# A change to a kernel

A Trainium2 kernel in Tile. Each change is traced through the code before it is run; then its result is given, and at the end why.

## The inputs

From the reference program:

~~~python
D_MODEL = 1024
BATCH = 1
SEQ = 1024
DEPTH = 1
ATT_HEADS = 8
HEAD_DIM = 64
D_ATT = ATT_HEADS * HEAD_DIM
Q_BLOCK = 128
ATT_SCALE = HEAD_DIM ** -0.5
FORGET_BIAS_MEAN = 2.0
D_CONV = 256
CONV_WIDTH = 31
POOL_WINDOWS = (2, 4, 8, 16)
N_POOL = len(POOL_WINDOWS)
POOL_GROUP = 64
D_POOL = N_POOL * POOL_GROUP
D_MIX = D_ATT + D_CONV + D_POOL
D_IN = 3 * D_ATT + ATT_HEADS + 2 * D_CONV + D_POOL
D_FF = 2816
FFN_CONV_WIDTH = 3
EPS = 1e-6
NEG = -1e30
kernel_name = 'hybrid_fox_conformer_pool_block'
_drawn_inputs = setup_inputs
def setup_inputs(seed: int = 0) -> dict:
    key = jax.random.key(seed)
    ks = jax.random.split(key, 20)
    f32 = jnp.float32
    L = DEPTH
    def nrm(k, shape, scale):
        return jax.random.normal(k, shape, f32) * scale
    return {
        'x': nrm(ks[0], (BATCH, SEQ, D_MODEL), 1.0),
        'norm1_g': 1.0 + nrm(ks[1], (L, D_MODEL), 0.02),
        'w_in': nrm(ks[2], (L, D_MODEL, D_IN), D_MODEL ** -0.5),
        'b_f': FORGET_BIAS_MEAN + nrm(ks[3], (L, ATT_HEADS), 0.5),
        'q_norm_g': 1.0 + nrm(ks[4], (L, HEAD_DIM), 0.02),
        'k_norm_g': 1.0 + nrm(ks[5], (L, HEAD_DIM), 0.02),
        'conv_dw_w': nrm(ks[6], (L, CONV_WIDTH, D_CONV), CONV_WIDTH ** -0.5),
        'conv_dw_b': nrm(ks[7], (L, D_CONV), 0.02),
        'conv_ln_g': 1.0 + nrm(ks[8], (L, D_CONV), 0.02),
        'conv_ln_b': nrm(ks[9], (L, D_CONV), 0.02),
        'conv_pw_w': nrm(ks[10], (L, D_CONV, D_CONV), D_CONV ** -0.5),
        'pool_w': nrm(ks[11], (L, N_POOL, POOL_GROUP, POOL_GROUP), POOL_GROUP ** -0.5),
        'pool_scale': 1.0 + nrm(ks[12], (L, D_POOL), 0.1),
        'w_out': nrm(ks[13], (L, D_MIX, D_MODEL), D_MIX ** -0.5),
        'norm2_g': 1.0 + nrm(ks[14], (L, D_MODEL), 0.02),
        'w_up': nrm(ks[15], (L, D_MODEL, 2 * D_FF), D_MODEL ** -0.5),
        'ffn_dw_w': nrm(ks[16], (L, FFN_CONV_WIDTH, 2 * D_FF), FFN_CONV_WIDTH ** -0.5),
        'w_down': nrm(ks[17], (L, D_FF, D_MODEL), D_FF ** -0.5),
    }
def setup_inputs(seed=0):
    import zlib
    import numpy as np
    out = dict(_drawn_inputs(seed))
    spreads = {}
    factors = {'norm1_g': 3.933,
     'q_norm_g': 8.0,
     'k_norm_g': 8.0,
     'conv_dw_b': 4.931,
     'conv_ln_g': 26.554,
     'conv_ln_b': 24.68,
     'norm2_g': 4.339}
    for name, (base, spread) in spreads.items():
        noise = np.random.default_rng([zlib.crc32(name.encode()), seed]).standard_normal(out[name].shape)
        drawn = base * np.exp(spread * noise) if base else spread * noise
        out[name] = __import__('jax').numpy.asarray(drawn.astype(out[name].dtype))
    for name, factor in factors.items():
        out[name] = (out[name] * factor).astype(out[name].dtype)
    return out
~~~

## The kernel

This version passes the check below.

~~~python
from contextlib import ExitStack
import concourse.bass as bass
import concourse.tile as tile
from concourse import mybir
from concourse.masks import make_identity
from concourse._compat import with_exitstack
F32 = mybir.dt.float32
F32R = mybir.dt.float32r
BF16 = mybir.dt.bfloat16
AF = mybir.ActivationFunctionType
ALU = mybir.AluOpType
AX = mybir.AxisListType
PSUM = bass.MemoryType.PSUM
P = 128
S = 1024
D = 1024
NT = S // P
KT = D // P
H = 8
DH = 64
D_IN = 2312
C_V, C_A, C_B, C_P = 1024, 1544, 1800, 2056
D_FF = 2816
NF = D_FF // P
CW = 31
PAD = CW - 1
EPS = 1e-6
BIG = 1e30
PC_G1, PC_CB, PC_LG, PC_LB, PC_PS = 0, 8, 10, 12, 14
PC_QG, PC_KG, PC_DW, PC_FW, PC_BF = 16, 17, 18, 80, 212
PC_N = 220
@with_exitstack
def tile_hybrid_block(ctx: ExitStack, tc: tile.TileContext, x: bass.AP, xT: bass.AP, prm: bass.AP,
                      g2: bass.AP, w_in: bass.AP, conv_pw: bass.AP, pool_w: bass.AP, w_out: bass.AP,
                      w_up: bass.AP, w_down: bass.AP, out: bass.AP):
    nc = tc.nc
    left = dict(side="left")
    right = dict(side="right")
    def split(dst_hi, dst_lo, src, lo=None):
        nc.scalar.copy(out=dst_hi, in_=src)
        (lo or nc.vector).tensor_tensor(out=dst_lo, in0=src, in1=dst_hi.bitcast(F32), op=ALU.subtract)
    def mm3(ps, a_hi, a_lo, b_hi, b_lo, first, last):
        nc.tensor.matmul(ps, a_hi, b_hi, start=first, stop=False)
        nc.tensor.matmul(ps, a_hi, b_lo, start=False, stop=False)
        nc.tensor.matmul(ps, a_lo, b_hi, start=False, stop=last)
    const = ctx.enter_context(tc.tile_pool(name="const", bufs=1, **left))
    mxa = ctx.enter_context(tc.tile_pool(name="mxa", bufs=2, **left))
    s8 = ctx.enter_context(tc.tile_pool(name="s8", bufs=6, **right))
    par = const.tile([P, PC_N], F32, name="par")
    nc.sync.dma_start(out=par, in_=prm)
    def pc(col):
        return par[:, col:col + 1]
    ident = const.tile([P, P], F32, name="ident")
    make_identity(nc, ident)
    sel = const.tile([P, H], F32R, name="sel")
    nc.vector.tensor_tensor(out=sel[0:64], in0=ident[0:64, 0:8], in1=ident[0:64, 32:40], op=ALU.add)
    nc.vector.tensor_tensor(out=sel[64:128], in0=ident[64:128, 64:72], in1=ident[64:128, 96:104], op=ALU.add)
    ident_b = const.tile([P, P], BF16, name="ident_b")
    nc.vector.tensor_copy(out=ident_b, in_=ident)
    mask_b = const.tile([P, P], BF16, name="mask_b")
    nc.gpsimd.memset(mask_b, 0.0)
    nc.gpsimd.affine_select(out=mask_b, in_=mask_b, pattern=[[-1, P]], compare_op=ALU.is_ge, fill=BIG, base=0,
                            channel_multiplier=1)
    nhalf = const.tile([P, H], F32, name="nhalf")
    nc.vector.memset(nhalf, -0.5)
    nqg = const.tile([P, 1], F32, name="nqg")
    nc.vector.scalar_tensor_tensor(out=nqg, in0=pc(PC_QG), scalar=-(DH ** -0.5), in1=pc(PC_KG), op0=ALU.mult,
                                   op1=ALU.mult)
    def rsqrt(dst, ss, n, cols):
        nc.gpsimd.tensor_scalar(out=dst, in0=ss, scalar1=1.0 / n, scalar2=EPS, op0=ALU.mult, op1=ALU.add)
        nc.gpsimd.tensor_tensor(out=dst, in0=dst, in1=nhalf[:, 0:cols], op=ALU.pow)
    cum_ctx = ExitStack()
    cumx = cum_ctx.enter_context(tc.tile_pool(name="cump", bufs=1, **right)).tile([P, 512], F32R, name="cumx")
    rstd = const.tile([P, NT], F32, name="rstd")
    pa = ExitStack()
    hp = pa.enter_context(tc.tile_pool(name="hp", bufs=1, **left))
    wp = pa.enter_context(tc.tile_pool(name="wp", bufs=16, **left))
    tp_ = pa.enter_context(tc.tile_pool(name="tp_", bufs=3, **left))
    pa2 = ExitStack()
    rp = pa2.enter_context(tc.tile_pool(name="rp", bufs=4, **right))
    sp = pa2.enter_context(tc.tile_pool(name="sp", bufs=2, **right))
    pmm = pa.enter_context(tc.tile_pool(name="pmm", bufs=6, space=PSUM))
    ptp = pa.enter_context(tc.tile_pool(name="ptp", bufs=2, space=PSUM))
    def raw(shape, name):
        t = rp.tile([P, 1056], F32, name=name, tag="raw")
        return t[0:shape[0], 0:shape[1]]
    def mmps():
        return pmm.tile([P, 512], F32, name="mm", tag="mm")
    def tpps():
        return ptp.tile([P, 512], F32, name="tp", tag="tp")
    hT = [[hp.tile([P, S], F32R, name=f"h{p}_{k}") for k in range(KT)] for p in "hl"]
    hhi, hlo = hT
    def load_xT(k):
        xr = raw((P, S), "xr")
        if k > 0:
            nc.sync.dma_start(out=xr, in_=xT[k * P:(k + 1) * P, :])
        for half in range(2):
            sl = slice(half * 512, half * 512 + 512)
            if k == 0:
                nc.sync.dma_start(out=xr[:, sl], in_=xT[0:P, sl])
            nc.scalar.activation(out=hhi[k][:, sl], in_=xr[:, sl], func=AF.Copy, scale=pc(PC_G1 + k))
            nc.vector.scalar_tensor_tensor(out=hlo[k][:, sl], in0=xr[:, sl], scalar=pc(PC_G1 + k),
                                           in1=hhi[k][:, sl].bitcast(F32), op0=ALU.mult, op1=ALU.subtract)
    wt = {}
    def load_w(k, c0, widths, lo=None):
        n = sum(widths)
        wr = raw((P, n), "wr")
        nc.sync.dma_start(out=wr, in_=w_in[k * P:(k + 1) * P, c0:c0 + n])
        o = 0
        for w in widths:
            t = wp.tile([P, 2, 264], F32R, name="w", tag="w")
            split(t[:, 0, 0:w], t[:, 1, 0:w], wr[:, o:o + w], lo)
            wt[(c0 + o, k)] = t
            o += w
    mcp = [mxa.tile([P, 4, 512], F32, name=f"mcp{g}", tag="mx") for g in range(2)]
    u = s8.tile([P, 2, 1056], F32, name="u", tag="s8")
    acc = s8.tile([P, 2, 1056], F32, name="acc", tag="s8")
    vv = [s8.tile([P, 2112], F32, name=f"v{i}", tag="s8")[:, 0:2048].rearrange("p (t c) -> p t c", t=NT)
          for i in range(2)]
    rb = s8.tile([P, 2112], F32, name="rb", tag="s8")[:, 0:S]
    put = s8.tile([P, 2, 1056], F32, name="pu", tag="s8")
    xst = [v.rearrange("p t c -> p (t c)")[:, a * D:(a + 1) * D] for v in vv for a in range(2)]
    pd = sp.tile([P, 2, 16], F32, name="pd", bufs=1)
    pw_hl = sp.tile([P, 2, 2, P], F32R, name="pw_hl", bufs=1)
    cw_hl = sp.tile([P, 2, 2, 256], F32R, name="cw_hl", bufs=1)
    fgt = sp.tile([P, NT, H], F32, name="fgt", bufs=1)
    nc.vector.memset(u[:, :, 0:PAD], 0.0)
    feats = [("b", 0), ("a", 0), ("b", 1), ("a", 1), ("p", 0), ("p", 1)]
    c_of = {"a": C_A, "b": C_B, "p": C_P}
    def feat_mm(ps, f, k, half):
        kind, i = f
        t = wt[(c_of[kind], k)]
        sl = slice(half * 512, half * 512 + 512)
        ws = slice(i * P, (i + 1) * P)
        mm3(ps, t[:, 0, ws], t[:, 1, ws], hhi[k][:, sl], hlo[k][:, sl], k == 0, k == KT - 1)
    def feat_evac(pss, f, half):
        kind, i = f
        sl = slice(half * 512, half * 512 + 512)
        if kind == "b":
            ub = u[:, i, PAD + half * 512:PAD + half * 512 + 512]
            nc.vector.tensor_tensor(out=ub, in0=pss, in1=rb[:, sl], op=ALU.mult)
            nc.scalar.activation(out=ub, in_=ub, func=AF.Sigmoid)
        if kind == "a":
            ua = u[:, i, PAD + half * 512:PAD + half * 512 + 512]
            ar = raw((P, 512), "ar")
            nc.vector.tensor_tensor(out=ar, in0=pss, in1=rb[:, sl], op=ALU.mult)
            nc.gpsimd.tensor_tensor(out=ua, in0=ar, in1=ua, op=ALU.mult)
        else:
            nc.vector.tensor_tensor(out=pu[i][:, 16 + half * 512:528 + half * 512], in0=pss, in1=rb[:, sl],
                                    op=ALU.mult)
    def x_stats(t):
        xt = xst[t % 4]
        nc.sync.dma_start(out=xt, in_=x[t * P:(t + 1) * P, :])
        nc.scalar.activation(out=xt, in_=xt, func=AF.Square, accum_out=ssq[:, t:t + 1])
    ones = sp.tile([P, P], F32, name="ones", bufs=1)
    nc.vector.memset(ones, 1.0)
    ssq = sp.tile([P, NT], F32, name="ssq", bufs=1)
    pu = []
    def row_bcast(half):
        ts = slice(half * 4, half * 4 + 4)
        rsqrt(rstd[:, ts], ssq[:, ts], D, 4)
        dg = acc[:, half, 0:512]
        for j in range(4):
            nc.vector.tensor_scalar(out=dg[:, j * P:(j + 1) * P], in0=ident,
                                    scalar1=rstd[:, half * 4 + j:half * 4 + j + 1], scalar2=None, op0=ALU.mult)
        ps = tpps()
        nc.tensor.matmul(ps, ones, dg, start=True, stop=True)
        nc.vector.tensor_copy(out=rb[:, half * 512:half * 512 + 512], in_=ps)
    def pool_work():
        pos = sp.tile([P, 16], F32, name="pos", bufs=1)
        nc.gpsimd.iota(pos, pattern=[[1, 16]], base=1, channel_multiplier=0,
                       allow_small_or_imprecise_dtypes=True)
        invw = sp.tile([P, 2], F32, name="invw", bufs=1)
        for g, w in enumerate((2, 4, 8, 16)):
            rows = slice((g % 2) * 64, (g % 2) * 64 + 64)
            nc.vector.tensor_scalar(out=pd[rows, g // 2, :], in0=pos[rows], scalar1=float(w), scalar2=None,
                                    op0=ALU.min)
            nc.vector.memset(invw[rows, g // 2:g // 2 + 1], 1.0 / w)
        nc.vector.reciprocal(out=pd, in_=pd)
        for i in range(2):
            cur = pu[i]
            for s in range(2 if i == 0 else 4):
                sh = 1 << s
                last = s == (1 if i == 0 else 3)
                nxt = raw((P, 1056), "pn")
                nc.vector.memset(nxt[:, 0:16], 0.0)
                rows = slice(64, P) if last else slice(0, P)
                nc.gpsimd.tensor_tensor(out=nxt[rows, 16:16 + S], in0=cur[rows, 16:16 + S],
                                        in1=cur[rows, 16 - sh:16 - sh + S], op=ALU.add)
                if last:
                    nc.vector.tensor_copy(out=nxt[0:64, 16:16 + S], in_=cur[0:64, 16:16 + S])
                cur = nxt
                yield
            ui = pu[i][:, 16:16 + S]
            m16 = sp.tile([P, 16], F32, name="m16")
            nc.vector.tensor_tensor(out=m16, in0=cur[:, 16:32], in1=pd[:, i, :], op=ALU.mult)
            nc.vector.tensor_tensor(out=m16, in0=m16, in1=ui[:, 0:16], op=ALU.subtract)
            d = raw((P, S), "d")
            nc.vector.scalar_tensor_tensor(out=d, in0=cur[:, 16:16 + S], scalar=invw[:, i:i + 1], in1=ui,
                                           op0=ALU.mult, op1=ALU.subtract)
            nc.vector.tensor_copy(out=d[:, 0:16], in_=m16)
            yield
            for half in range(2):
                dhl = sp.tile([P, 2, 512], F32R, name="dhl", tag="shl")
                split(dhl[:, 0], dhl[:, 1], d[:, half * 512:half * 512 + 512])
                ps = tpps()
                mm3(ps, pw_hl[:, 0, i, :], pw_hl[:, 1, i, :], dhl[:, 0], dhl[:, 1], True, True)
                nc.vector.tensor_scalar(out=mcp[half][:, 2 + i, :], in0=ps, scalar1=pc(PC_PS + i), scalar2=None,
                                        op0=ALU.mult)
                yield
    def taps(c):
        for half in range(2):
            o = half * 512
            a = acc[:, c, o:o + 512]
            nc.vector.tensor_scalar(out=a, in0=u[:, c, o:o + 512], scalar1=pc(PC_DW + c * CW),
                                    scalar2=pc(PC_CB + c), op0=ALU.mult, op1=ALU.add)
            yield
            for j in range(1, CW):
                nc.vector.scalar_tensor_tensor(out=a, in0=u[:, c, o + j:o + j + 512],
                                               scalar=pc(PC_DW + c * CW + j), in1=a, op0=ALU.mult, op1=ALU.add)
                yield
    def conv_tail(half):
        o = half * 512
        yt = raw((P, S), "y").rearrange("p (t c) -> p t c", t=4)
        for t in range(4):
            ps = tpps()
            for c in range(2):
                nc.tensor.transpose(out=ps[:, c * P:(c + 1) * P], in_=acc[:, c, o + t * P:o + (t + 1) * P],
                                    identity=ident)
            st = sp.tile([P, 6], F32, name="st")
            nc.vector.bn_stats(out=st, in_=ps[:, 0:256])
            mv = sp.tile([P, 2], F32, name="mv")
            nc.vector.bn_aggr(out=mv, in_=st)
            rs = sp.tile([P, 1], F32, name="rs")
            rsqrt(rs, mv[:, 1:2], 1.0, 1)
            nc.vector.tensor_scalar(out=yt[:, t, :], in0=ps[:, 0:256], scalar1=mv[:, 0:1], scalar2=rs, op0=ALU.subtract,
                                    op1=ALU.mult)
            yield
        shl = []
        for c in range(2):
            ps = tpps()
            for t in range(4):
                nc.tensor.transpose(out=ps[:, t * P:(t + 1) * P], in_=yt[:, t, c * P:(c + 1) * P], identity=ident)
            sf = raw((P, 512), "sf")
            nc.scalar.activation(out=sf, in_=ps, func=AF.Silu, scale=pc(PC_LG + c), bias=pc(PC_LB + c))
            s_ = sp.tile([P, 2, 512], F32R, name="s_", tag="shl")
            split(s_[:, 0], s_[:, 1], sf)
            shl.append(s_)
            yield
        for n in range(2):
            ps = tpps()
            for c in range(2):
                mm3(ps, cw_hl[:, 0, c, n * P:(n + 1) * P], cw_hl[:, 1, c, n * P:(n + 1) * P],
                    shl[c][:, 0], shl[c][:, 1], c == 0, c == 1)
            nc.vector.tensor_copy(out=mcp[half][:, n, :], in_=ps)
            yield
    def side_work():
        yield from taps(0)
        yield from taps(1)
        yield from conv_tail(0)
        yield from conv_tail(1)
        yield from pool_work()
    bg = side_work()
    def step(n):
        for _ in range(n):
            next(bg, None)
    early, late = feats[:2], feats[2:]
    fps = {(f, half): mmps() for f in early for half in range(2)}
    for k in range(KT):
        load_w(k, C_A, (256, 256))
        load_xT(k)
        for f in early:
            for half in range(2):
                feat_mm(fps[f, half], f, k, half)
    for t in range(NT):
        x_stats(t)
    for k in range(KT):
        load_w(k, C_P, (256,), nc.gpsimd)
    pu += [put[:, i, :] for i in range(2)]
    for i in range(2):
        nc.vector.memset(pu[i][:, 0:16], 0.0)
    for half in range(2):
        row_bcast(half)
    for f in early:
        for half in range(2):
            feat_evac(fps[f, half], f, half)
    for f in late:
        for half in range(2):
            ps = mmps()
            for k in range(KT):
                feat_mm(ps, f, k, half)
            feat_evac(ps, f, half)
            step(7)
    cwr = raw((P, 512), "cwr").rearrange("p (c n) -> p c n", c=2)
    nc.sync.dma_start(out=cwr, in_=conv_pw.rearrange("(c p) n -> p c n", p=P))
    split(cw_hl[:, 0], cw_hl[:, 1], cwr)
    pwr = raw((P, 256), "pwr").rearrange("p (c n) -> p c n", c=2)
    nc.vector.memset(pwr, 0.0)
    for g in range(4):
        ps_ = slice((g % 2) * 64, (g % 2) * 64 + 64)
        nc.sync.dma_start(out=pwr[ps_, g // 2, (g % 2) * 64:(g % 2) * 64 + 64], in_=pool_w[g])
    split(pw_hl[:, 0], pw_hl[:, 1], pwr)
    tok_chunks = [(C_V, 256), (C_V + 256, 264), (0, 256), (512, 256), (256, 256), (768, 256)]
    qk = {}
    def tok_mm(c0, w, t):
        ps = mmps()
        ts = slice(t * P, (t + 1) * P)
        for k in range(KT):
            w_ = wt[(c0, k)]
            mm3(ps[:, 0:w], hhi[k][:, ts], hlo[k][:, ts], w_[:, 0, 0:w], w_[:, 1, 0:w], k == 0, k == KT - 1)
        return ps
    def gate_cumsum():
        fz = sp.tile([P, NT * H], F32, name="fz", bufs=1)
        z = fgt.rearrange("p t h -> p (t h)")
        nc.vector.scalar_tensor_tensor(out=fz, in0=z, scalar=-1.0, in1=z, op0=ALU.mult, op1=ALU.max)
        nc.scalar.activation(out=fz, in_=fz, func=AF.Exp, scale=-1.0)
        nc.vector.tensor_scalar(out=fz, in0=fz, scalar1=1.0, scalar2=None, op0=ALU.add)
        nc.scalar.activation(out=fz, in_=fz, func=AF.Ln)
        nc.vector.scalar_tensor_tensor(out=fz, in0=z, scalar=0.0, in1=fz, op0=ALU.min, op1=ALU.subtract)
        lf = raw((H, S), "lf")
        for half in range(2):
            ps = tpps()
            for j in range(4):
                t = half * 4 + j
                nc.tensor.transpose(out=ps[0:H, j * P:(j + 1) * P], in_=fz[:, t * H:(t + 1) * H], identity=ident)
            nc.vector.tensor_copy(out=lf[:, half * 512:half * 512 + 512], in_=ps[0:H, :])
        cum = raw((H, S), "cum")
        nc.vector.tensor_tensor_scan(out=cum, data0=lf, data1=lf, initial=0.0, op0=ALU.add, op1=ALU.min)
        nc.vector.memset(cumx.bitcast(F32), 0.0)
        ch = raw((H, S), "ch")
        nc.vector.tensor_copy(out=ch.bitcast(F32R), in_=cum)
        for half in range(2):
            sl, r = slice(half * 512, half * 512 + 512), half * 64
            nc.vector.tensor_copy(out=cumx[r:r + H], in_=ch[:, sl])
            nc.vector.tensor_tensor(out=cumx[r + 32:r + 32 + H], in0=cum[:, sl], in1=ch[:, sl], op=ALU.subtract)
    qkT = {}
    qkp_ctx = ExitStack()
    def move(dst, src):
        nc.sync.dma_start(out=dst.bitcast(F32), in_=src.bitcast(F32))
    def prep_pair(pr, bank):
        ch, off = pr // 2, (pr % 2) * P
        te, to = [[qkp.tile([P, S], F32R, name=n, tag=n) for n in ("qT", "kh", "kl")] for _ in range(2)]
        qkT[2 * pr], qkT[2 * pr + 1] = te, to
        a, b = slice(0, 64), slice(64, 128)
        for src in range(2):
            for half in range(2):
                ps = bank()
                sl = slice(half * 512, half * 512 + 512)
                for j in range(4):
                    nc.tensor.transpose(out=ps[:, j * P:(j + 1) * P],
                                        in_=qk[src, ch][:, half * 4 + j, off:off + P], identity=ident)
                if src == 0:
                    hi, ho = te[0][:, sl], to[0][:, sl]
                    lo = qkl.tile([P, 512], F32R, name="ql")
                    nc.scalar.activation(out=hi, in_=ps, func=AF.Copy, scale=nqg)
                    nc.vector.scalar_tensor_tensor(out=lo, in0=ps, scalar=nqg, in1=hi.bitcast(F32), op0=ALU.mult,
                                                   op1=ALU.subtract)
                    move(ho[b], hi[b])
                    move(ho[a], lo[b])
                    move(hi[b], lo[a])
                else:
                    hi, lo = te[1][:, sl], te[2][:, sl]
                    split(hi, lo, ps)
                    for e in (1, 2):
                        te_, to_ = te[e][:, sl], to[e][:, sl]
                        move(to_[b], te_[b])
                        move(to_[a], te_[b])
                        move(te_[b], te_[a])
                yield
    for k in range(KT):
        load_w(k, C_V, (256, 264), nc.gpsimd)
    for ci, (c0, w) in enumerate(tok_chunks):
        if ci >= 2:
            dst = s8.tile([P, 2112], F32, name="qk", tag="s8")[:, 0:2048].rearrange("p (t c) -> p t c", t=NT)
            qk[ci % 2, (ci - 2) // 2] = dst
        if ci == 4:
            for _ in bg:
                pass
            pa2.close()
            qkl = qkp_ctx.enter_context(tc.tile_pool(name="qkl", bufs=1, **right))
            qkp = qkp_ctx.enter_context(tc.tile_pool(name="qkp", bufs=3, **right))
            bg = prep_pair(0, tpps)
        for t in range(NT):
            ps = tok_mm(c0, w, t)
            if ci + 2 < len(tok_chunks):
                load_w(t, tok_chunks[ci + 2][0], (256,), nc.gpsimd)
            if ci < 2:
                nc.scalar.activation(out=vv[ci][:, t, :], in_=ps[:, 0:256], func=AF.Copy, scale=rstd[:, t:t + 1])
                if ci == 1:
                    nc.vector.scalar_tensor_tensor(out=fgt[:, t, :], in0=ps[:, 256:264],
                                                   scalar=rstd[:, t:t + 1],
                                                   in1=par[:, PC_BF:PC_BF + H], op0=ALU.mult, op1=ALU.add)
                step(3)
            else:
                sq = tp_.tile([P, DH], F32, name="sq")
                ss = tp_.tile([P, 4], F32, name="ss")
                for e in range(4):
                    nc.scalar.activation(out=sq, in_=ps[:, e * DH:(e + 1) * DH], func=AF.Square,
                                         scale=rstd[:, t:t + 1], accum_out=ss[:, e:e + 1])
                rsqrt(ss, ss, DH, 4)
                nc.gpsimd.tensor_scalar(out=ss, in0=ss, scalar1=rstd[:, t:t + 1], scalar2=None, op0=ALU.mult)
                nc.vector.tensor_tensor(out=dst[:, t, :].rearrange("p (h d) -> p h d", d=DH),
                                        in0=ps[:, 0:256].rearrange("p (h d) -> p h d", d=DH),
                                        in1=ss[:, :, None].broadcast_to([P, 4, DH]), op=ALU.mult)
                step(3 if ci < 4 else 1)
        if ci == 1:
            gate_cumsum()
    for _ in bg:
        pass
    pa.close()
    mxb = ctx.enter_context(tc.tile_pool(name="mxb", bufs=4, **left))
    matt = [mxb.tile([P, 4, 512], F32, name=f"matt{g}", tag="mx") for g in range(2)]
    pb = ExitStack()
    bp = pb.enter_context(tc.tile_pool(name="bp", bufs=2, **left))
    psS = pb.enter_context(tc.tile_pool(name="psS", bufs=2, space=PSUM))
    psT = pb.enter_context(tc.tile_pool(name="psT", bufs=2, space=PSUM))
    psX = pb.enter_context(tc.tile_pool(name="psX", bufs=2, space=PSUM))
    psF = pb.enter_context(tc.tile_pool(name="psF", bufs=2, space=PSUM))
    def xbank():
        return psX.tile([P, 512], F32, name="px", tag="px")
    def fbank():
        return psF.tile([P, 512], F32, name="f", tag="f")
    hd = {}
    def prep_head(h):
        vhl = bp.tile([P, NT, P], F32R, name="vhl")
        src = vv[h // 4][:, :, (h % 4) * DH:(h % 4) * DH + DH]
        split(vhl[:, :, 0:DH], vhl[:, :, DH:P], src, nc.gpsimd)
        ck = bp.tile([P, S], F32, name="ck")
        for half in range(2):
            ps = fbank()
            sl, hr = slice(half * 512, half * 512 + 512), slice(half * 64, half * 64 + 64)
            nc.tensor.matmul(ps, sel[hr, h:h + 1].broadcast_to([64, P]), cumx[hr], start=True, stop=True)
            nc.scalar.copy(out=ck[:, sl], in_=ps)
        hd[h] = (vhl, ck)
    pr_t = {}
    def scores(h, g):
        qT, kh, kl = qkT[h]
        vhl, ck = hd[h]
        for i in (2 * g, 2 * g + 1):
            n = (i + 1) * P
            pt = bp.tile([P, S], F32, name="p", bufs=6)
            m = bp.tile([P, 2], F32, name="m", bufs=6)
            init = 3e38
            for c0 in range(0, n, 512):
                c1 = min(n, c0 + 512)
                ps = psS.tile([P, 512], F32, name="s", tag="s")
                for b, part in enumerate((kh, kl)):
                    nc.tensor.matmul(ps[:, 0:c1 - c0], qT[:, i * P:(i + 1) * P], part[:, c0:c1], start=b == 0,
                                     stop=b == 1 and c1 < n)
                if c1 == n:
                    nc.tensor.matmul(ps[:, n - P - c0:n - c0], ident_b, mask_b, start=False, stop=True)
                mc = m[:, c0 // 512:c0 // 512 + 1]
                nc.vector.tensor_tensor_reduce(out=pt[:, c0:c1], in0=ps[:, 0:c1 - c0], in1=ck[:, c0:c1], scale=1.0,
                                               scalar=init, op0=ALU.add, op1=ALU.min, accum_out=mc)
                init = mc
            l = bp.tile([P, 2], F32, name="l", bufs=6)
            nc.scalar.activation(out=pt[:, 0:n], in_=pt[:, 0:n], func=AF.Exp, scale=-1.0, bias=init,
                                 accum_out=l[:, 0:1])
            nc.vector.reciprocal(out=l[:, 1:2], in_=l[:, 0:1])
            nc.gpsimd.tensor_tensor(out=pt[:, 0:n], in0=pt[:, 0:n], in1=l[:, 1:2].broadcast_to([P, n]), op=ALU.mult)
            pr_t[h, i] = pt
    def values(h, g):
        vhl, ck = hd[h]
        p0, p1 = pr_t[h, 2 * g], pr_t[h, 2 * g + 1]
        po = xbank()
        for jj in range(g + 1):
            ps = psT.tile([P, 512], F32, name="t", tag="t")
            j0, j1 = 2 * jj, 2 * jj + 1
            srcs = [(p0, j0), (p1, j0), (p1, j1)] if jj == g else [(p0, j0), (p1, j0), (p0, j1), (p1, j1)]
            for a, (p, j) in enumerate(srcs):
                nc.tensor.transpose(out=ps[:, a * P:(a + 1) * P], in_=p[:, j * P:(j + 1) * P], identity=ident)
            n = len(srcs) * P
            pt = bp.tile([P, 2, 512], F32R, name="pt", bufs=4)
            split(pt[:, 0, 0:n], pt[:, 1, 0:n], ps[:, 0:n])
            c = 512 - n if jj == g else 0
            for b in range(2):
                if jj == 0 and b == 1:
                    pt0 = pt
                else:
                    nc.tensor.matmul(po[:, 0:256], vhl[:, j0, :], pt[:, b, 0:256], start=jj + b == 0, stop=False)
                nc.tensor.matmul(po[:, c:256], vhl[:, j1, :], pt[:, b, 256:n], start=False, stop=False)
        nc.tensor.matmul(po[:, 0:256], vhl[:, 0, :], pt0[:, 1, 0:256], start=False, stop=True)
        r = slice((h % 2) * 64, (h % 2) * 64 + 64)
        tmp = bp.tile([P, 256], F32, name="at")
        nc.scalar.copy(out=tmp[r, :], in_=po[64:128, 0:256])
        o = (g % 2) * 256
        nc.vector.tensor_tensor(out=matt[g // 2][r, h // 2, o:o + 256], in0=po[0:64, 0:256], in1=tmp[r, :], op=ALU.add)
    x2 = [None] * 4
    wo = {}
    def load_wo(half, k0, pool, bufs=2):
        sl = slice(half * 512, half * 512 + 512)
        for a in range(2):
            t = s8.tile([P, 2112], F32R, name="wo", tag="s8")[:, 0:2048].rearrange("p (k a n) -> p k a n", k=2, a=2)
            for b in range(2):
                k = k0 + 2 * a + b
                wr = pool.tile([P, 512], F32, name="wor", bufs=bufs)
                nc.sync.dma_start(out=wr, in_=w_out[k * P:(k + 1) * P, sl])
                split(t[:, b, 0], t[:, b, 1], wr, nc.gpsimd)
                wo[k, half] = t[:, b]
    def x2_slice(t, half):
        return x2[t // 2][:, (t % 2) * D + half * 512:(t % 2) * D + half * 512 + 512]
    def mix_mm(ps, m, half, k0):
        for n in range(4):
            w = wo[k0 + n, half]
            mm3(ps, m[:, 0, n, :], m[:, 1, n, :], w[:, 0], w[:, 1], n == 0, n == 3)
    def mix_out(g, half):
        for t in range(4 * g, 4 * g + 4):
            m = bp.tile([P, 2, 4, P], F32R, name="ms", bufs=1)
            o = (t % 4) * P
            split(m[:, 0], m[:, 1], mcp[g][:, :, o:o + P], nc.gpsimd)
            xr = bp.tile([P, 512], F32, name="wor")
            sl = slice(half * 512, half * 512 + 512)
            nc.sync.dma_start(out=xr, in_=x[t * P:(t + 1) * P, sl])
            ps = fbank()
            mix_mm(ps, m, half, 4)
            nc.vector.tensor_tensor(out=x2_slice(t, half), in0=ps, in1=xr, op=ALU.add)
            yield
    def mix_work():
        x2[0] = mxb.tile([P, 2048], F32, name="x2", tag="mx")
        x2[1] = mxb.tile([P, 2048], F32, name="x2", tag="mx")
        load_wo(0, 4, bp)
        yield from mix_out(0, 0)
        while not prep_done[0]:
            yield
        load_wo(1, 4, bp)
        yield from mix_out(0, 1)
        x2[2] = mxa.tile([P, 2048], F32, name="x2", tag="mx")
        x2[3] = s8.tile([P, 2112], F32, name="x2s", tag="s8")[:, 0:2048]
        yield from mix_out(1, 0)
        load_wo(0, 0, bp)
        yield from mix_out(1, 1)
    prep_done = [False]
    fill = mix_work()
    stages = [(h, g) for h in range(H) for g in (3, 0, 2, 1)]
    LOOK = 2
    prep_head(0)
    for st in stages[:LOOK]:
        scores(*st)
    pp = None
    for n, (h, g) in enumerate(stages):
        if n % 4 == 0 and h + 1 < H:
            prep_head(h + 1)
        if n + LOOK < len(stages):
            scores(*stages[n + LOOK])
        if n % 8 == 1 and h + 2 < H:
            pp = prep_pair(h // 2 + 1, fbank)
        if pp is not None:
            next(pp, None)
            prep_done[0] |= h == 5 and n % 8 == 7
        values(h, g)
        if n >= 4 and (n % 2 == 0 or prep_done[0]):
            next(fill, None)
    for _ in fill:
        pass
    pb.close()
    qkp_ctx.close()
    cum_ctx.close()
    hp2 = ctx.enter_context(tc.tile_pool(name="hp2", bufs=1, **left))
    h2hi = hp2.tile([P, KT, S], F32R, name="h2hi")
    h2lo = hp2.tile([P, KT, S], F32R, name="h2lo")
    pcx = ExitStack()
    cp = pcx.enter_context(tc.tile_pool(name="cp", bufs=2, **left))
    psU = ctx.enter_context(tc.tile_pool(name="psU", bufs=2, space=PSUM))
    psC = pcx.enter_context(tc.tile_pool(name="psC", bufs=2, space=PSUM))
    psD = pcx.enter_context(tc.tile_pool(name="psD", bufs=2, space=PSUM))
    g2b = cp.tile([P, D], F32, name="g2b", bufs=1)
    nc.sync.dma_start(out=g2b, in_=g2)
    ms = {}
    def mix_att(t, half):
        g, o = t // 4, (t % 4) * P
        if half == 0:
            ms[t] = cp.tile([P, 2, 4, P], F32R, name="ms", bufs=4)
            split(ms[t][:, 0], ms[t][:, 1], matt[g][:, :, o:o + P])
        ps = psC.tile([P, 512], F32, name="c", tag="c")
        mix_mm(ps, ms[t], half, 0)
        xs = x2_slice(t, half)
        nc.vector.tensor_tensor(out=xs, in0=ps, in1=xs, op=ALU.add)
    SKEW = 2
    load_wo(1, 0, cp, 4)
    for t in range(SKEW):
        mix_att(t, 0)
    for t in range(NT):
        mix_att(t, 1)
        if t + SKEW < NT:
            mix_att(t + SKEW, 0)
        xh = cp.tile([P, D], F32, name="xh")
        xs = x2[t // 2][:, (t % 2) * D:(t % 2) * D + D]
        ss = cp.tile([P, 1], F32, name="ss2")
        nc.scalar.activation(out=xh, in_=xs, func=AF.Square, accum_out=ss)
        rsqrt(ss, ss, D, 1)
        nc.vector.scalar_tensor_tensor(out=xh, in0=xs, scalar=ss, in1=g2b, op0=ALU.mult, op1=ALU.mult)
        for q in range(2):
            ps = psD.tile([P, 512], F32, name="d", tag="d")
            for j in range(4):
                nc.tensor.transpose(out=ps[:, j * P:(j + 1) * P], in_=xh[:, (q * 4 + j) * P:(q * 4 + j + 1) * P],
                                    identity=ident)
            ks, ts = slice(q * 4, q * 4 + 4), slice(t * P, (t + 1) * P)
            split(h2hi[:, ks, ts], h2lo[:, ks, ts], ps.rearrange("p (k n) -> p k n", k=4))
    pcx.close()
    ep = ctx.enter_context(tc.tile_pool(name="ep", bufs=3, **left))
    psY = ctx.enter_context(tc.tile_pool(name="psY", bufs=4, space=PSUM))
    wu, wd, gg = {}, {}, {}
    def load_up(f):
        r = mxb.tile([P, 2, KT, P], F32, name="wur", tag="mx")
        nc.sync.dma_start(out=r[:, 0], in_=w_up[f])
        nc.sync.dma_start(out=r[:, 1], in_=w_up[NF + f])
        for e in range(2):
            t = s8.tile([P, 2112], F32R, name="wu", tag="s8")[:, 0:2048].rearrange("p (a k n) -> p a k n", a=2, k=KT)
            split(t[:, 0], t[:, 1], r[:, e])
            wu[e, f] = t
    def load_down(f):
        dr = ep.tile([P, D], F32, name="wdr", bufs=1)
        nc.sync.dma_start(out=dr, in_=w_down[f * P:(f + 1) * P, :])
        t = s8.tile([P, 2112], F32R, name="wd", tag="s8")[:, 0:2048].rearrange("p (a n) -> p a n", a=2)
        split(t[:, 0], t[:, 1], dr)
        wd[f] = t
    def up(f):
        a = []
        for e in range(2):
            ps = psU.tile([P, S], F32, name="u", tag="u")
            t = wu[e, f]
            for half in range(2):
                sl = slice(half * 512, half * 512 + 512)
                for k in range(KT):
                    mm3(ps[:, sl], t[:, 0, k, :], t[:, 1, k, :], h2hi[:, k, sl], h2lo[:, k, sl], k == 0, k == KT - 1)
            w0 = PC_FW + (e * NF + f) * 3
            ac = ep.tile([P, S], F32, name="ac", bufs=2)
            nc.scalar.activation(out=ac, in_=ps, func=AF.Copy, scale=pc(w0 + 2))
            nc.vector.scalar_tensor_tensor(out=ac[:, 1:S], in0=ps[:, 0:S - 1], scalar=pc(w0 + 1), in1=ac[:, 1:S],
                                           op0=ALU.mult, op1=ALU.add)
            nc.vector.scalar_tensor_tensor(out=ac[:, 2:S], in0=ps[:, 0:S - 2], scalar=pc(w0), in1=ac[:, 2:S],
                                           op0=ALU.mult, op1=ALU.add)
            if e == 0:
                nc.scalar.activation(out=ac, in_=ac, func=AF.Silu)
            a.append(ac)
        nc.gpsimd.tensor_tensor(out=a[1], in0=a[1], in1=a[0], op=ALU.mult)
        gt = ep.tile([P, 2, S], F32R, name="gt", bufs=4)
        split(gt[:, 0], gt[:, 1], a[1])
        gg[f] = gt
    def down(fs, last):
        for t in range(NT):
            ts = slice(t * P, (t + 1) * P)
            for half in range(2):
                sl = slice(half * 512, half * 512 + 512)
                ps = psY.tile([P, 512], F32, name="y", tag="y")
                for n, f in enumerate(fs):
                    mm3(ps, gg[f][:, 0, ts], gg[f][:, 1, ts], wd[f][:, 0, sl], wd[f][:, 1, sl], n == 0,
                        n == len(fs) - 1)
                xs = x2_slice(t, half)
                with tc.high_priority():
                    nc.vector.tensor_tensor(out=xs, in0=xs, in1=ps, op=ALU.add)
                if last:
                    nc.sync.dma_start(out=out[ts, sl], in_=xs)
    load_up(0)
    for f in range(NF):
        if f + 1 < NF:
            load_up(f + 1)
        up(f)
        if f >= 2:
            load_down(f - 2)
        if f >= 3 and f % 2 == 1:
            down((f - 3, f - 2), False)
    load_down(NF - 2)
    load_down(NF - 1)
    down((NF - 2, NF - 1), True)
_INS = ["x", "xT", "prm", "g2", "w_in", "conv_pw", "pool_w", "w_out", "w_up", "w_down"]
_OUTS = [((1024, 1024), "float32")]
def _layout(i):
    import numpy as np
    def cols(a):
        return np.asarray(a).reshape(-1, P).T
    x = np.asarray(i["x"])[0]
    prm = np.concatenate([
        cols(i["norm1_g"][0]), cols(i["conv_dw_b"][0]), cols(i["conv_ln_g"][0]), cols(i["conv_ln_b"][0]),
        cols(i["pool_scale"][0]),
        cols(np.tile(np.asarray(i["q_norm_g"][0]), 2)), cols(np.tile(np.asarray(i["k_norm_g"][0]), 2)),
        np.asarray(i["conv_dw_w"][0]).reshape(CW, 2, P).transpose(2, 1, 0).reshape(P, 2 * CW),
        np.asarray(i["ffn_dw_w"][0]).reshape(3, 2 * NF, P).transpose(2, 1, 0).reshape(P, 6 * NF),
        np.tile(np.asarray(i["b_f"][0])[None], (P, 1)),
    ], axis=1)
    return {
        "x": x,
        "xT": x.T,
        "prm": prm,
        "g2": np.tile(np.asarray(i["norm2_g"][0])[None], (P, 1)),
        "w_in": np.asarray(i["w_in"])[0],
        "conv_pw": np.asarray(i["conv_pw_w"])[0],
        "pool_w": np.asarray(i["pool_w"])[0],
        "w_out": np.asarray(i["w_out"])[0],
        "w_up": np.asarray(i["w_up"])[0].reshape(KT, P, 2 * NF, P).transpose(2, 1, 0, 3),
        "w_down": np.asarray(i["w_down"])[0],
    }
def kernel(**inputs):
    import numpy as _np
    import concourse.bacc as _bacc
    import concourse.tile as _tile
    from concourse import mybir as _mybir
    from concourse.bass_utils import run_bass_kernel_spmd as _run
    laid = _layout(inputs)
    nc = _bacc.Bacc("TRN2", target_bir_lowering=False, num_devices=1)
    arrays, args = {}, []
    for name in _INS:
        a = _np.ascontiguousarray(laid[name])
        arrays[f"in_{name}_dram"] = a
        args.append(nc.dram_tensor(f"in_{name}_dram", a.shape, _mybir.dt.from_np(a.dtype), kind="ExternalInput").ap())
    for i, (shape, dtype) in enumerate(_OUTS):
        dt = _mybir.dt.from_np(_np.dtype(dtype))
        args.append(nc.dram_tensor(f"out_{i}_dram", shape, dt, kind="ExternalOutput").ap())
    with _tile.TileContext(nc, schedule_with_timeline_sim=True) as tc:
        tile_hybrid_block(tc, *args)
    r = _run(nc, [arrays], core_ids=[0])
    got = tuple(r.results[0][f"out_{i}_dram"] for i in range(len(_OUTS)))
    return got[0].reshape(1, S, D)
~~~

## The check

Each version is built for the chip and then run in the instruction-level simulator with its race detector on. The run must end, and the outputs must be finite and agree with the reference within bounds. A version can fail by a data race, a semaphore race, a deadlock, NaN or inf, wrong values, a read of memory that it has not written, or a refusal by the build. The simulator fills memory that was never written with NaN and refuses most reads of bytes that still belong to an earlier tile. Tile gives a tile its slot at its first write; tiles of one tag take their slots in the order in which the code first writes them, while other ready work may be reordered; a deadlock over slots is found when the kernel is built.

## Change 1, to the kernel above

~~~diff
--- before.py
+++ after.py
@@ -52,9 +52,8 @@
         return par[:, col:col + 1]
     ident = const.tile([P, P], F32, name="ident")
     make_identity(nc, ident)
-    sel = const.tile([P, H], F32R, name="sel")
-    nc.vector.tensor_tensor(out=sel[0:64], in0=ident[0:64, 0:8], in1=ident[0:64, 32:40], op=ALU.add)
-    nc.vector.tensor_tensor(out=sel[64:128], in0=ident[64:128, 64:72], in1=ident[64:128, 96:104], op=ALU.add)
+    sel = const.tile([64, H], F32R, name="sel")
+    nc.vector.tensor_tensor(out=sel, in0=ident[0:64, 0:8], in1=ident[0:64, 32:40], op=ALU.add)
     ident_b = const.tile([P, P], BF16, name="ident_b")
     nc.vector.tensor_copy(out=ident_b, in_=ident)
     mask_b = const.tile([P, P], BF16, name="mask_b")
@@ -64,22 +63,23 @@
     nhalf = const.tile([P, H], F32, name="nhalf")
     nc.vector.memset(nhalf, -0.5)
     nqg = const.tile([P, 1], F32, name="nqg")
-    nc.vector.scalar_tensor_tensor(out=nqg, in0=pc(PC_QG), scalar=-(DH ** -0.5), in1=pc(PC_KG), op0=ALU.mult,
-                                   op1=ALU.mult)
+    nc.vector.tensor_scalar(out=nqg, in0=pc(PC_QG), scalar1=-(DH ** -0.5), scalar2=None, op0=ALU.mult)
     def rsqrt(dst, ss, n, cols):
         nc.gpsimd.tensor_scalar(out=dst, in0=ss, scalar1=1.0 / n, scalar2=EPS, op0=ALU.mult, op1=ALU.add)
         nc.gpsimd.tensor_tensor(out=dst, in0=dst, in1=nhalf[:, 0:cols], op=ALU.pow)
     cum_ctx = ExitStack()
-    cumx = cum_ctx.enter_context(tc.tile_pool(name="cump", bufs=1, **right)).tile([P, 512], F32R, name="cumx")
+    cumx = cum_ctx.enter_context(tc.tile_pool(name="cump", bufs=1, **right)).tile([64, S], F32R, name="cumx")
     rstd = const.tile([P, NT], F32, name="rstd")
     pa = ExitStack()
     hp = pa.enter_context(tc.tile_pool(name="hp", bufs=1, **left))
     wp = pa.enter_context(tc.tile_pool(name="wp", bufs=16, **left))
     tp_ = pa.enter_context(tc.tile_pool(name="tp_", bufs=3, **left))
     pa2 = ExitStack()
-    rp = pa2.enter_context(tc.tile_pool(name="rp", bufs=4, **right))
+    rp = pa2.enter_context(tc.tile_pool(name="rp", bufs=5, **right))
     sp = pa2.enter_context(tc.tile_pool(name="sp", bufs=2, **right))
-    pmm = pa.enter_context(tc.tile_pool(name="pmm", bufs=6, space=PSUM))
+    psS_ctx = ExitStack()
+    psS = psS_ctx.enter_context(tc.tile_pool(name="psS", bufs=2, space=PSUM))
+    pmm = pa.enter_context(tc.tile_pool(name="pmm", bufs=4, space=PSUM))
     ptp = pa.enter_context(tc.tile_pool(name="ptp", bufs=2, space=PSUM))
     def raw(shape, name):
         t = rp.tile([P, 1056], F32, name=name, tag="raw")
@@ -185,7 +185,7 @@
                 nxt = raw((P, 1056), "pn")
                 nc.vector.memset(nxt[:, 0:16], 0.0)
                 rows = slice(64, P) if last else slice(0, P)
-                nc.gpsimd.tensor_tensor(out=nxt[rows, 16:16 + S], in0=cur[rows, 16:16 + S],
+                nc.vector.tensor_tensor(out=nxt[rows, 16:16 + S], in0=cur[rows, 16:16 + S],
                                         in1=cur[rows, 16 - sh:16 - sh + S], op=ALU.add)
                 if last:
                     nc.vector.tensor_copy(out=nxt[0:64, 16:16 + S], in_=cur[0:64, 16:16 + S])
@@ -265,7 +265,8 @@
         for _ in range(n):
             next(bg, None)
     early, late = feats[:2], feats[2:]
-    fps = {(f, half): mmps() for f in early for half in range(2)}
+    fps = {(f, half): mmps() if f[0] == "a" else psS.tile([P, 512], F32, name="s", tag="s")
+           for f in early for half in range(2)}
     for k in range(KT):
         load_w(k, C_A, (256, 256))
         load_xT(k)
@@ -327,21 +328,17 @@
         cum = raw((H, S), "cum")
         nc.vector.tensor_tensor_scan(out=cum, data0=lf, data1=lf, initial=0.0, op0=ALU.add, op1=ALU.min)
         nc.vector.memset(cumx.bitcast(F32), 0.0)
-        ch = raw((H, S), "ch")
-        nc.vector.tensor_copy(out=ch.bitcast(F32R), in_=cum)
-        for half in range(2):
-            sl, r = slice(half * 512, half * 512 + 512), half * 64
-            nc.vector.tensor_copy(out=cumx[r:r + H], in_=ch[:, sl])
-            nc.vector.tensor_tensor(out=cumx[r + 32:r + 32 + H], in0=cum[:, sl], in1=ch[:, sl], op=ALU.subtract)
+        nc.vector.tensor_copy(out=cumx[0:H], in_=cum)
+        nc.vector.tensor_tensor(out=cumx[32:32 + H], in0=cum, in1=cumx[0:H].bitcast(F32), op=ALU.subtract)
     qkT = {}
     qkp_ctx = ExitStack()
-    def move(dst, src):
-        nc.sync.dma_start(out=dst.bitcast(F32), in_=src.bitcast(F32))
+    rows = [slice(0, 64), slice(64, 128)]
     def prep_pair(pr, bank):
         ch, off = pr // 2, (pr % 2) * P
-        te, to = [[qkp.tile([P, S], F32R, name=n, tag=n) for n in ("qT", "kh", "kl")] for _ in range(2)]
-        qkT[2 * pr], qkT[2 * pr + 1] = te, to
-        a, b = slice(0, 64), slice(64, 128)
+        tl = []
+        for e in range(2):
+            tl.append([qkp.tile([P, S], F32R, name=n, tag=n) for n in ("qT", "kh", "kl")])
+            qkT[2 * pr + e] = tl[e]
         for src in range(2):
             for half in range(2):
                 ps = bank()
@@ -349,23 +346,17 @@
                 for j in range(4):
                     nc.tensor.transpose(out=ps[:, j * P:(j + 1) * P],
                                         in_=qk[src, ch][:, half * 4 + j, off:off + P], identity=ident)
-                if src == 0:
-                    hi, ho = te[0][:, sl], to[0][:, sl]
-                    lo = qkl.tile([P, 512], F32R, name="ql")
-                    nc.scalar.activation(out=hi, in_=ps, func=AF.Copy, scale=nqg)
-                    nc.vector.scalar_tensor_tensor(out=lo, in0=ps, scalar=nqg, in1=hi.bitcast(F32), op0=ALU.mult,
-                                                   op1=ALU.subtract)
-                    move(ho[b], hi[b])
-                    move(ho[a], lo[b])
-                    move(hi[b], lo[a])
-                else:
-                    hi, lo = te[1][:, sl], te[2][:, sl]
-                    split(hi, lo, ps)
-                    for e in (1, 2):
-                        te_, to_ = te[e][:, sl], to[e][:, sl]
-                        move(to_[b], te_[b])
-                        move(to_[a], te_[b])
-                        move(te_[b], te_[a])
+                for e in range(2):
+                    r, o = rows[e], rows[1 - e]
+                    qT, kh, kl = tl[e]
+                    hi, lo, gain = (qT, qT, nqg[r]) if src == 0 else (kh, kl, par[r, PC_KG:PC_KG + 1])
+                    ro = o if src == 0 else r
+                    nc.scalar.activation(out=hi[r, sl], in_=ps[r, :], func=AF.Copy, scale=gain)
+                    nc.vector.scalar_tensor_tensor(out=lo[ro, sl], in0=ps[r, :], scalar=gain,
+                                                   in1=hi[r, sl].bitcast(F32), op0=ALU.mult, op1=ALU.subtract)
+                    if src == 1:
+                        for t in (kh, kl):
+                            nc.sync.dma_start(out=t[o, sl].bitcast(F32), in_=t[r, sl].bitcast(F32))
                 yield
     for k in range(KT):
         load_w(k, C_V, (256, 264), nc.gpsimd)
@@ -377,7 +368,6 @@
             for _ in bg:
                 pass
             pa2.close()
-            qkl = qkp_ctx.enter_context(tc.tile_pool(name="qkl", bufs=1, **right))
             qkp = qkp_ctx.enter_context(tc.tile_pool(name="qkp", bufs=3, **right))
             bg = prep_pair(0, tpps)
         for t in range(NT):
@@ -412,9 +402,8 @@
     matt = [mxb.tile([P, 4, 512], F32, name=f"matt{g}", tag="mx") for g in range(2)]
     pb = ExitStack()
     bp = pb.enter_context(tc.tile_pool(name="bp", bufs=2, **left))
-    psS = pb.enter_context(tc.tile_pool(name="psS", bufs=2, space=PSUM))
-    psT = pb.enter_context(tc.tile_pool(name="psT", bufs=2, space=PSUM))
-    psX = pb.enter_context(tc.tile_pool(name="psX", bufs=2, space=PSUM))
+    psT = pb.enter_context(tc.tile_pool(name="psT", bufs=3, space=PSUM))
+    psX = pb.enter_context(tc.tile_pool(name="psX", bufs=1, space=PSUM))
     psF = pb.enter_context(tc.tile_pool(name="psF", bufs=2, space=PSUM))
     def xbank():
         return psX.tile([P, 512], F32, name="px", tag="px")
@@ -428,8 +417,8 @@
         ck = bp.tile([P, S], F32, name="ck")
         for half in range(2):
             ps = fbank()
-            sl, hr = slice(half * 512, half * 512 + 512), slice(half * 64, half * 64 + 64)
-            nc.tensor.matmul(ps, sel[hr, h:h + 1].broadcast_to([64, P]), cumx[hr], start=True, stop=True)
+            sl = slice(half * 512, half * 512 + 512)
+            nc.tensor.matmul(ps, sel[:, h:h + 1].broadcast_to([64, P]), cumx[:, sl], start=True, stop=True)
             nc.scalar.copy(out=ck[:, sl], in_=ps)
         hd[h] = (vhl, ck)
     pr_t = {}
@@ -438,8 +427,8 @@
         vhl, ck = hd[h]
         for i in (2 * g, 2 * g + 1):
             n = (i + 1) * P
-            pt = bp.tile([P, S], F32, name="p", bufs=6)
-            m = bp.tile([P, 2], F32, name="m", bufs=6)
+            pt = bp.tile([P, 256 * (g + 1)], F32, name=f"p{g}", bufs=2)
+            m = bp.tile([P, 2], F32, name="m", bufs=8)
             init = 3e38
             for c0 in range(0, n, 512):
                 c1 = min(n, c0 + 512)
@@ -453,7 +442,7 @@
                 nc.vector.tensor_tensor_reduce(out=pt[:, c0:c1], in0=ps[:, 0:c1 - c0], in1=ck[:, c0:c1], scale=1.0,
                                                scalar=init, op0=ALU.add, op1=ALU.min, accum_out=mc)
                 init = mc
-            l = bp.tile([P, 2], F32, name="l", bufs=6)
+            l = bp.tile([P, 2], F32, name="l", bufs=8)
             nc.scalar.activation(out=pt[:, 0:n], in_=pt[:, 0:n], func=AF.Exp, scale=-1.0, bias=init,
                                  accum_out=l[:, 0:1])
             nc.vector.reciprocal(out=l[:, 1:2], in_=l[:, 0:1])
@@ -532,7 +521,7 @@
     prep_done = [False]
     fill = mix_work()
     stages = [(h, g) for h in range(H) for g in (3, 0, 2, 1)]
-    LOOK = 2
+    LOOK = 3
     prep_head(0)
     for st in stages[:LOOK]:
         scores(*st)
@@ -553,6 +542,7 @@
     for _ in fill:
         pass
     pb.close()
+    psS_ctx.close()
     qkp_ctx.close()
     cum_ctx.close()
     hp2 = ctx.enter_context(tc.tile_pool(name="hp2", bufs=1, **left))
~~~

### Trace

1. The hunks in the diff's order.
- `sel` becomes `[64, H]`, written by one add.
- `nqg` keeps only the q gain times -1/8.
- `cumx` becomes `[64, S]`; `rp` gets 5 buffers; `psS` (2 banks) opens before `pmm`, which shrinks to 4.
- The pool-window add moves from GpSimd to VectorE.
- The early "b" accumulators move into `psS`.
- `gate_cumsum` writes `cumx` in two instructions after the memset and drops `ch`.
- `prep_pair` writes each head's halves directly; `qkl` and `move` go.
- `psT` gets 3 banks and `psX` 1. `prep_head` takes column slices of `cumx`.
- Score tiles become `p{g}`, 2 buffers of 256(g+1) columns; `m` and `l` get 8 buffers.
- `LOOK` is 3; `psS_ctx.close()` follows `pb.close()`.

2. Does the decay broadcast still give the cumulative sum? `sel` row p, column h is 1 for p = h and p = 32+h. `cumx` is zeroed over 64 rows; rows 0-7 get rounded `cum`, and rows 32-39 get `cum` minus `cumx[0:H]`. The matmul contracts 64 rows into a `[128, 512]` bank and yields hi + lo of head h. Every row read was written by the memset. The subtract has both inputs at partition 0 and its output at 32, and its rows do not overlap those it reads. This one closes.

3. PSUM banks. Phase one: `psS` 2 + `pmm` 4 + `ptp` 2 = 8. `pa.close()` removes the upper two pools; then `psS` 2 + `psT` 3 + `psX` 1 + `psF` 2 = 8. After `pb.close()` and `psS_ctx.close()`: `psU` 2 x 2 banks + `psC` 2 + `psD` 2 = 8. The stack order is last in, first out throughout. Early tiles: two "b" in `psS`, two "a" in `pmm`; late feats use one bank at a time.

4. SBUF in the first phase, in bytes per partition, padded to 32. Left: const 2048 (par 896, ident 512, sel 32, `ident_b` and `mask_b` 512, three small 96), `mxa` 16384, `hp` 65536, `wp` 16 x 2112 = 33792, `tp_` 864; total 118624. Right: `s8` 6 x 8448 = 50688, `cump` 4096, `rp` 5 x 4224 = 21120, and `sp`. `sp`: pd 128, pw_hl 2048, cw_hl 4096, fgt 256, ones 512, ssq 32, pos 64, invw 32, m16 128, shl 8192, st/mv/rs 192, fz 256; total 15936. The right side is 91840 and the sum 210464. The Trainium skill's SBUF page gives about 208 KiB usable, so about 2,400 bytes remain.

5. Later phases. After `pa2.close()` the right side is 50688 + 4096 + `qkp` 36864 = 91648, with the left at 118624: 210272. Before the change `cump` held 2048 and `qkl` 2048, the same sum, so the first phase's sum exceeds this accepted one by only 192 bytes. In attention, `bp` holds vhl 8192, ck 8192, p 2 x (1024+2048+3072+4096) = 20480, m and l 512, wor 4096, pt 16384, at 2048, ms 4096: 64000. Left 2048 + 16384 + 32768 + 64000 = 115200; with 91648 the total is 206848. It fits.

6. Does `prep_pair` fill all 128 rows of each tile? For e = 0, src = 0: ACT writes `qT[0:64]`, and VectorE writes the remainder to `qT[64:128]`. For src = 1: `kh[0:64]` and `kl[0:64]` are computed and DMAs copy each to rows 64-127. Contraction gives (qhi + qlo)·kh, then (qhi + qlo)·kl. For e = 1 the halves are mirrored consistently. Both halves of the columns are covered by `sl`. The gains multiply to -(1/8)·qg·kg, since k now carries `par[r, PC_KG]`; the layout tiles both gains twice over 128 rows. The values match.

7. Operand legality there: in0 is PSUM at partition 0 or 64, the scalar and in1 are SBUF at the same start, and the output starts at the other half. There is one PSUM tensor input and one SBUF tensor input, so the VectorE page's cross-quadrant rule for two SBUF tensor inputs does not apply. Outputs are SBUF, and the DMA copies SBUF to SBUF. The moved pool add has two SBUF inputs both starting at 0 or both at 64, so that hazard does not arise either. `rows` in `pool_work` is local and does not clash with the new list.

8. Do the lookahead and the pair preparation meet in the right order? Pair 1 starts at n = 1; its four bodies run at n = 1, 2, 3, 4. Stage 8, the first of head 2, is scored at n = 5. Pair 2 runs at 9 to 12 and stage 16 is scored at 13; pair 3 at 17 to 20, stage 24 at 21. Each piece precedes its reader by one trip. `prep_head(1)` is at n = 0 and stage 4 at n = 1; `prep_head(7)` is at 24 and stage 28 at 25.

9. Can slots deadlock? `qkp` has 3 per tag: heads 0, 1, 2 take three, and head 3 needs head 0's. Head 0's last scores (stage 3) are issued at n = 0, before pair 1. Head 5 needs head 2's, whose last scores are issued at n = 8, before n = 9. While e = 1 waits, the pair holds an `fbank`, but those scores need only `psS`, `ck` and `p` tiles. Their releases come earlier in the program.

10. Do two `p{g}` slots suffice with four stages outstanding? At trip n stages n to n+3 are live, four distinct g. Stage n+4 reuses g only at trip n+1, after `values` of n. The widest write is n = (2g+2)·128 = 256(g+1), exactly the tile. `values` reads `p0` only up to block 2g, which was written. `vhl` and `ck` with two slots: `prep_head(h+1)` at 4h follows the values of head h-1.

11. `psX` with one bank: the next `po` waits for the copy and add of the previous one, which need nothing from the later stage. `raw` gains a buffer and loses a user (`ch`), so pressure falls. The `gate_cumsum` readers and writers are VectorE instructions whose dependences Tile orders.

12. No fault was found. The riskiest new access is the score read of head 2's `kh` and `kl` at n = 5. The trip count closes it: the fourth body ran at n = 4, with Tile's dependence on the DMA copies. The space margin of about 2,400 bytes in the first phase is the next concern. The forecast is a pass.

Verdict before the run: it passes the check (chance of passing: 87 in 100).

### Result

The version passed the check.

## Why change 1 passed

A near version read memory that it had not written, or went out of bounds:

~~~text
RuntimeError: Attempt to read data for sbuf tensor kh_3149 (id: 365) accessed memory that's potentially conflicting with
  - dhl_2264 (line 204, id: 274)
~~~

From that version to this one (the hunks that bear on the fault; 11 others are left out):

~~~diff
--- before.py
+++ after.py
@@ -533,5 +522,5 @@
     fill = mix_work()
     stages = [(h, g) for h in range(H) for g in (3, 0, 2, 1)]
-    LOOK = 4
+    LOOK = 3
     prep_head(0)
     for st in stages[:LOOK]:
~~~

The tightest place is the order inside the stage loop: `scores(*stages[n + LOOK])` stands before `next(pp, None)`. Pair 1 is created at n = 1, and its four bodies run at n = 1, 2, 3 and 4. The fourth writes columns 512 to 1023 of `kh` and `kl`.

Stage 8 is (2, 3), the first of head 2. For i = 6 it reads `part[:, c0:c1]` at 0:512 and then 512:896. With `LOOK = 3` it is issued at n = 5, one trip after the last write. Pairs 2 and 3 repeat this: bodies at 9-12 and 17-20, scores at 13 and 21.

The near version had `LOOK = 4`. There stage 8 is issued at n = 4, ahead of the fourth body, so the second half of `kh` has no writer yet. Head 2 takes the third `kh` slot, never used before, so its bytes still belonged to `dhl`, a tile of the closed `sp` pool; the message names that pair of tensors. It does not name the reading instruction; the `scores` matmul at columns 512:896 is likely.

The rule, from the code and the message: Tile orders a read only after writes that the program has already issued. The original kernel's `LOOK = 2` issued stage 8 at n = 6.

On a chip. No chip run of this version is shown, and a pass in the simulator leaves that open.

The trace in hindsight. Step 8 decided it: the fourth body at n = 4, "Stage 8, the first of head 2, is scored at n = 5". Step 12 names the same read as the riskiest, and the near run failed on `kh`.

Step 11 is false in "The `gate_cumsum` readers and writers are VectorE instructions": the function also issues `AF.Exp` and `AF.Ln` on ScalarE and `nc.tensor.transpose`, and `cumx` is read by a TensorE matmul in `prep_head`. Tile orders those too, so the finding stands.

Step 7 is false for k in "the output starts at the other half": that holds only when `src == 0`. When `src == 1`, `ro` is `r`, so the remainder goes to `kl` at the same start partition as its inputs. The conclusion about two SBUF tensor inputs is unchanged. Step 9 is incomplete in "those scores need only `psS`, `ck` and `p` tiles": `scores` also takes `m` and `l` slots. They have 8 buffers each and a stage takes two, so the finding stands.

Recounted and right: 210464 and 210272 bytes, about 2,400 spare in the first phase, 64000 for `bp`, eight banks in each phase. The pass settles the doubts about space and slots for this build. No step rested on left-out lines.

To carry over. When a lookahead over stages is lengthened, list by trip number when the generator issues its last write of each tile and when the first stage that reads it is issued, including which of the two stands first within one trip.
